# A change to a kernel

A Trainium2 kernel in Tile for eight cores. Each change is traced through the code before it is run; then its result is given, and at the end why.

## The inputs

From the reference program:

~~~python
D_MODEL = 1024
BATCH = 1
SEQ = 512
DEPTH = 2
HEAD_DIM = 64
ATT_HEADS = 6
CONV_GROUPS = 4
RWKV_HEADS = 6
ATT_W = ATT_HEADS * HEAD_DIM
CONV_W = CONV_GROUPS * HEAD_DIM
RWKV_W = RWKV_HEADS * HEAD_DIM
D_MIX = ATT_W + CONV_W + RWKV_W
DIFF_HALF = HEAD_DIM // 2
CONV_K = 3
DECAY_LORA = 64
ICLR_LORA = 64
GATE_LORA = 128
RWKV_SPLITS = (RWKV_W, RWKV_W, RWKV_W, DECAY_LORA, ICLR_LORA, GATE_LORA)
RWKV_COLS = 3 * RWKV_W + DECAY_LORA + ICLR_LORA + GATE_LORA
N_IN = 3 * ATT_W + 3 * CONV_W + RWKV_COLS
D_FF = 4 * D_MODEL
Q_BLOCK = 128
NORM_EPS = 1e-6
GN_EPS = 64e-5
kernel_name = 'hymba_diffattn_shortconv_rwkv7'
_drawn_inputs = setup_float32
def setup_float32(seed: int = 0) -> dict:
    key = jax.random.key(0)
    ks = iter(jax.random.split(key, 32))
    f32 = jnp.float32
    nrm = lambda shape, scale: jax.random.normal(next(ks), shape, f32) * scale
    uni = lambda shape: jax.random.uniform(next(ks), shape, f32)
    L = DEPTH
    return {
        'x': nrm((BATCH, SEQ, D_MODEL), 1.0),
        'norm_mix_g': 1.0 + nrm((L, D_MODEL), 0.02),
        'w_in': nrm((L, D_MODEL, N_IN), D_MODEL ** -0.5),
        'lam_q1': nrm((L, DIFF_HALF), 0.1),
        'lam_k1': nrm((L, DIFF_HALF), 0.1),
        'lam_q2': nrm((L, DIFF_HALF), 0.1),
        'lam_k2': nrm((L, DIFF_HALF), 0.1),
        'subln_g': 1.0 + nrm((L, HEAD_DIM), 0.02),
        'conv_w': nrm((L, CONV_K, CONV_W), CONV_K ** -0.5),
        'shift_mu': uni((L, RWKV_COLS)),
        'rwkv_w0': -6.0 + 5.0 * uni((L, RWKV_W)),
        'rwkv_w_up': nrm((L, DECAY_LORA, RWKV_W), 0.1 * DECAY_LORA ** -0.5),
        'rwkv_a0': nrm((L, RWKV_W), 0.1),
        'rwkv_a_up': nrm((L, ICLR_LORA, RWKV_W), 0.5 * ICLR_LORA ** -0.5),
        'rwkv_g_up': nrm((L, GATE_LORA, RWKV_W), GATE_LORA ** -0.5),
        'rwkv_k_k': 0.85 + nrm((L, RWKV_W), 0.02),
        'rwkv_k_a': 1.0 + nrm((L, RWKV_W), 0.02),
        'rwkv_r_k': nrm((L, RWKV_HEADS, HEAD_DIM), 0.1),
        'lnx_g': 1.0 + nrm((L, RWKV_W), 0.02),
        'lnx_b': nrm((L, RWKV_W), 0.02),
        'w_out': nrm((L, D_MIX, D_MODEL), D_MIX ** -0.5),
        'norm_mlp_g': 1.0 + nrm((L, D_MODEL), 0.02),
        'w_mlp_up': nrm((L, D_MODEL, D_FF), D_MODEL ** -0.5),
        'w_mlp_down': nrm((L, D_FF, D_MODEL), D_FF ** -0.5),
        'final_norm_g': 1.0 + nrm((D_MODEL,), 0.02),
    }
def setup_float32(seed=0):
    import zlib
    import numpy as np
    out = dict(_drawn_inputs(seed))
    spreads = {}
    factors = {'lam_q1': 4.0,
     'subln_g': 4.887,
     'rwkv_w_up': 8.0,
     'rwkv_a0': 3.852,
     'rwkv_k_k': 5.642,
     'rwkv_k_a': 6.025,
     'lnx_g': 8.0,
     'lnx_b': 7.828,
     'final_norm_g': 2.87}
    for name, (base, spread) in spreads.items():
        noise = np.random.default_rng([zlib.crc32(name.encode()), seed]).standard_normal(out[name].shape)
        drawn = base * np.exp(spread * noise) if base else spread * noise
        out[name] = __import__('jax').numpy.asarray(drawn.astype(out[name].dtype))
    for name, factor in factors.items():
        out[name] = (out[name] * factor).astype(out[name].dtype)
    return out
def setup_inputs():
    return {k: jnp.asarray(v).astype(jnp.bfloat16) for k, v in setup_float32(0).items()}
~~~

## The kernel

This version passes the check below. Parts that the changes do not touch are left out, as marked.

~~~python
import math
import numpy as np
import ml_dtypes
from concourse import bass, mybir
from concourse.replica_groups import get_dma_mask_from_physical, logical_to_physical_core_id
BF = mybir.dt.bfloat16
F32 = mybir.dt.float32
AF = mybir.ActivationFunctionType
OP = mybir.AluOpType
X = mybir.AxisListType.X
L = 2
T = 512
D = 1024
NK = 8
C1 = -math.exp(-0.5) * 0.5
EPS = 1e-6
GN_EPS = 64e-5
NEG = -1.0e30
GROUPS = [list(range(8))]
SET_B = "natural_log_exp_and_others"
SET_A = "exp_and_others"
def input_shard_spec():
    return {
        "w_mlp_up": (None, None, ("core_a", "core_b", "hbm")),
        "w_mlp_down": (None, ("core_a", "core_b", "hbm"), None),
    }
def _consts():
    i = np.arange(128)
    same = (i[:, None] // 64) == (i[None, :] // 64)
# ... lines 30 to 32 left out
    def put(name, a):
        cols[name] = (sum(p.shape[1] for p in parts), a.shape[1])
        parts.append(np.asarray(a, np.float32))
# ... lines 36 to 54 left out
def kernel(tc, ins, outs):
    nc = tc.nc
    V, S, G, PE = nc.vector, nc.scalar, nc.gpsimd, nc.tensor
# ... lines 58 to 72 left out
    ):
        def ps(shape, dt=F32):
            return pp.tile(shape, dt, name="ps", tag="ps")
        def psq(shape, dt=F32):
            return pq.tile(shape, dt, name="psq", tag="psq")
        NOSYNC = mybir.DependencyInfo(mybir.DependencyClass.NoSync, mybir.DependencyReason.DATA)
        def after(later, earlier):
            tc.add_manual_dep(later.ins, earlier.ins.name, NOSYNC, reason="act table order")
        tabs = {"cur": None, "tail": []}
        def table(name):
            t = S.preload_act_table_set(name)
            for e in tabs["tail"]:
                after(t, e)
            tabs["cur"], tabs["tail"] = t, []
            return t
        def act(*a, **k):
            ins_ = S.activation(*a, **k)
            after(ins_, tabs["cur"])
            tabs["tail"].append(ins_)
            return ins_
        xt = [ap.tile([128, D], BF, name=f"xt{t}") for t in range(4)]
        for t in range(4):
            nc.sync.dma_start(out=xt[t][:], in_=ins["x"][0, t * 128:(t + 1) * 128, :])
        cta = cp.tile([128, 384], BF, name="cta")
        ctb = cp.tile([128, cc_np.shape[1] - 384], BF, name="ctb")
        nc.scalar.dma_start(out=cta[:], in_=const_dram[:, 0:384])
        def con(name):
            o, n = cc_cols[name]
            return cta[:, o:o + n] if o < 384 else ctb[:, o - 384:o - 384 + n]
        class Params:
            def __init__(self, nm, n):
                self.t = cp.tile([n, 128], BF, name="prow" + nm)
                self.n, self.nm, self.row = 0, nm, {}
            def rows(self, name, n):
                self.row[name] = self.n
                self.n += n
                return self.t[self.row[name]:self.n, :]
            def dup(self, name, src):
                r = self.rows(name, L)
                G.dma_start(out=r.rearrange("l (d c) -> l d c", d=2), in_=src.unsqueeze(1).broadcast_to([L, 2, 64]))
            def finish(self):
                n = self.n
                p = ps([128, 128], BF)
                PE.transpose(p[:, 0:n], self.t[0:n, :], con("ident")[0:n, 0:n])
                self.p = cp.tile([128, n], F32, name="prm" + self.nm)
                V.tensor_copy(self.p[:], p[:, 0:n])
            def derive(self, nm, mul, add):
                o = cp.tile([128, self.n], F32, name=nm + self.nm)
                V.tensor_scalar(o[:], self.p[:], mul, add, op0=OP.mult, op1=OP.add)
                return o
        def h_tiles(l):
            ts = [ap.tile([128, 2, T + 2], BF, name=f"hT{i}_{l}", tag=f"hT{i}") for i in range(4)]
            for t in ts:
                G.memset(t[:, :, 0:2], 0.0)
            return ts
        h = h_tiles(0)
        PG, PA, PB = Params("g", 16), Params("a", 18), Params("b", 36)
        mu = ins["shift_mu"]
        G.dma_start(out=PG.rows("gmix", 16), in_=ins["norm_mix_g"].rearrange("l (k p) -> (l k) p", p=128))
        G.dma_start(out=PA.rows("mu_lora", L), in_=mu[:, 1152:1280])
        for j, nm in enumerate(("mu_r", "mu_k", "mu_v")):
            PA.dup(nm, mu[:, bass.ds(hd * 64 + 384 * j, 64)])
        for nm in ("k_k", "w0", "a0", "k_a"):
            PA.dup(nm, ins["rwkv_" + nm][:, bass.ds(hd * 64, 64)])
        PA.dup("r_k", ins["rwkv_r_k"].rearrange("l h d -> l (h d)")[:, bass.ds(hd * 64, 64)])
        G.dma_start(out=PB.rows("mu_g", L), in_=mu[:, 1280:1408])
        for nm in ("lnx_g", "lnx_b"):
            PB.dup(nm, ins[nm][:, bass.ds(hd * 64, 64)])
        PB.dup("subln", ins["subln_g"][:, :])
        G.dma_start(out=PB.rows("conv", 12), in_=ins["conv_w"].rearrange("l j (c p) -> (l j c) p", p=128))
        G.dma_start(out=PB.rows("gmlp", 16), in_=ins["norm_mlp_g"].rearrange("l (k p) -> (l k) p", p=128))
        lamt = cp.tile([128, 4, L, 32], BF, name="lamt")
        A0, R0 = 0, 1920
        SP = nc.sync
        def load_a(l):
            w = {}
            wv = w_in[l].rearrange("(k p) n -> p k n", p=128)
            w["in"] = wp.tile([128, NK, 512], BF, name=f"w_in{l}", tag="w_in")
# ... lines 151 to 153 left out
            w["lup"] = wp.tile([128, 64], BF, name=f"lup{l}")
# ... lines 155 to 163 left out
            w["gup"] = wp.tile([128, 384], BF, name=f"gup{l}")
            SP.dma_start(out=w["gup"][:], in_=ins["rwkv_g_up"][l])
            w["cg"] = wp.tile([128, NK, 896], BF, name=f"w_cg{l}", tag="w_cg")
# ... lines 167 to 169 left out
        def load_b(l, w, gate=None):
            w["out"] = wp.tile([128, 8, D], BF, name=f"w_out{l}", tag="w_out")
            w["up"] = wp.tile([128, NK, 512], BF, name=f"w_up{l}", tag="w_up")
            w["down"] = wp.tile([128, 4, D], BF, name=f"w_down{l}", tag="w_down")
# ... lines 174 to 184 left out
        xo = ap.tile([64, D], BF, name="xo")
        nc.sync.dma_start(out=xo[:], in_=ins["x"][0][bass.ds(pid * 64, 64), :])
        load_b(0, w)
        biases = cp.tile([128, 3], F32, name="biases")
# ... lines 189 to 191 left out
        b_eps, b_gn, b_kk = biases[:, 0:1], biases[:, 1:2], biases[:, 2:3]
        ident, onesbd = con("ident"), con("onesbd")
        identf = cp.tile([128, 128], F32, name="identf")
        gfin = cp.tile([64, D], BF, name="gfin")
        SP.dma_start(out=gfin[:], in_=ins["final_norm_g"][:].partition_broadcast(64))
        table(SET_B)
        ssq = kp.tile([128, 2, 4], F32, name="ssq")
        junk = [ap.tile([128, 512], BF, name="junk", tag=f"junk{i}") for i in range(2)]
        fill = kp.tile([128, 512], BF, name="fill")
        V.memset(fill[:], 1.0)
        warm = ps([128, 512])
        for _ in range(14):
# ... lines 204 to 209 left out
        rs0 = kp.tile([128, 4], F32, name="rs0")
        act(rs0[:], ssq[:, 0], AF.Ln, scale=1.0 / D, bias=b_eps)
        act(rs0[:], rs0[:], AF.Exp, scale=-0.5)
        dg = [kp.tile([128, 128], BF, name=f"dg{t}") for t in range(4)]
# ... lines 214 to 230 left out
        def par(name, i, t=None):
            P = next(q for q in (PG, PA, PB) if name in q.row)
            c = P.row[name] + i
            return (P.p if t is None else t)[:, c:c + 1]
        def par_omu(name, i):
            return par(name, i, omu["a" if name in PA.row else "b"])
        def gcols(gname, l):
            P = next(q for q in (PG, PA, PB) if gname in q.row)
            c = P.row[gname] + l * NK
            return P.p[:, c:c + NK].unsqueeze(2).broadcast_to([128, NK, 64])
        def inv_rms(x_res, power):
            sq = kp.tile([128, NK, 64], BF, name="sq")
            sp = psq([128, 64])
            for i in range(4):
                S.activation(sq[:, 2 * i:2 * i + 2], x_res[:, 2 * i:2 * i + 2], AF.Square)
                for k in range(2 * i, 2 * i + 2):
                    PE.matmul(sp[:], lhsT=con("ones"), rhs=sq[:, k, :], start=k == 0, stop=k == NK - 1)
            r = kp.tile([128, 64], F32, name="rstd")
            act(r[:], sp[:], AF.Ln, scale=1.0 / D, bias=b_eps)
            act(r[:], r[:], AF.Exp, scale=power)
            return r, sq
        def norm_to(x_res, gname, l, dst):
            xg = kp.tile([128, NK, 64], F32, name="xg")
            for i in range(4):
                V.tensor_mul(xg[:, 2 * i:2 * i + 2], x_res[:, 2 * i:2 * i + 2], gcols(gname, l)[:, 2 * i:2 * i + 2])
            r, sq = inv_rms(x_res, -0.5)
            n = NK // len(dst)
            for i in range(len(dst)):
                V.tensor_mul(dst[i][:], xg[:, n * i:n * i + n], r[:].unsqueeze(1).broadcast_to([128, n, 64]))
            return sq
        def keep_warm(rhs, n):
            p = ps([128, rhs.shape[-1]])
            for _ in range(n):
                PE.matmul(p[:], lhsT=con("ones"), rhs=rhs, start=True, stop=True)
        zf = cp.tile([128, 256], BF, name="zf")
        V.memset(zf[:], 0.0)
        def spin(n, last):
            for _ in range(n):
                for q in range(2):
                    qs = slice(q * 64, q * 64 + 64)
                    after(PE.matmul(op_[qs, 256:512], lhsT=con("ones")[qs, 0:64], rhs=zf[qs, :], start=False, stop=True,
                                    skip_group_check=True), last)
        def allgather(dst, src, view, repeat="R p k t -> S p k (R t)"):
            with tc.collective(replica_groups=GROUPS, shared_outs=[d[:] for d in dst], sems=len(dst)) as c:
                for i in range(len(dst)):
                    inc = c.remote_dma_broadcast_einops(view(dst[i]), src[i][:], remote_sem=c.sems[i],
                                                        repeat=repeat)
                    c.wait_inc(c.sems[i], inc, acquire=[dst[i][:]])
        for l in range(L):
            if l > 0:
                h = h_tiles(l)
                hn = [kp.tile([128, 2, 64], BF, name=f"hn{i}") for i in range(4)]
# ... lines 283 to 285 left out
            table(SET_A)
            def hk(k, c0, n):
                return h[k // 2][:, k % 2, c0:c0 + n]
            def mixed(p, nm, dst, dve=False):
                tmp = k2.tile([128, 256], F32, name="mixtmp")
                if dve:
                    V.tensor_scalar(tmp[:], p[:, 0:256], par(nm, l), 0.0, op0=OP.mult, op1=OP.add)
                else:
                    S.activation(tmp[:], p[:, 0:256], AF.Copy, scale=par(nm, l))
                V.scalar_tensor_tensor(dst, p[:, 1:257], par_omu(nm, l), tmp[:], op0=OP.mult, op1=OP.add)
            projs = []
            def proj_fold(c0):
                p = ps([128, 257])
                for k in range(NK):
                    for hf in range(2):
                        projs.append(PE.matmul(p[hf * 64:hf * 64 + 64, :], lhsT=w["in"][:, k, c0:c0 + 64],
                                               rhs=hk(k, 1 + 256 * hf, 257), start=k == 0, stop=k == NK - 1))
                return p
            op_ = po.tile([128, 512], F32, name="op_")
            PE.matmul(op_[:, 256:512], lhsT=con("ones"), rhs=zf[:], start=True, stop=True)
            zk = kp.tile([128, 256], BF, name="zk")
            zr = kp.tile([128, 256], BF, name="zr")
            zv = kp.tile([128, 256], BF, name="zv")
            zl = kp.tile([128, 512], BF, name="zl")
            th = kp.tile([64, 512], BF, name="th")
# ... lines 311 to 320 left out
            zkk = kp.tile([128, 256], BF, name="zkk")
            V.tensor_scalar(zkk[:], zk[:], par("k_k", l), 0.0, op0=OP.mult, op1=OP.add)
            sqk = kp.tile([128, 256], BF, name="sqk")
# ... lines 324 to 331 left out
            tw = kp.tile([128, 256], F32, name="tw")
            tw_i = act(tw[:], wps[:], AF.Tanh, scale=0.5, bias=par("w0", l, hpr))
            ta = kp.tile([128, 256], BF, name="ta")
# ... lines 335 to 338 left out
            ssm = kp.tile([128, 256], F32, name="ssm")
            V.tensor_scalar_max(ssm[:], ssp[:], 1e-24)
            act(ssm[:], ssm[:], AF.Ln, scale=float(2 ** 20))
            nkk = kp.tile([128, 256], BF, name="nkk")
            nkk_i = act(nkk[:], ssm[:], AF.Exp, scale=-0.5, bias=b_kk)
            pr, pv = proj_fold(64), proj_fold(128)
            ho = [kp.tile([128, 2, 66], BF, name=f"ho{i}") for i in range(4)]
# ... lines 346 to 350 left out
            tw1 = kp.tile([128, 256], F32, name="tw1")
            V.tensor_scalar(tw1[:], tw[:], 1.0, 0.0, op0=OP.add, op1=OP.add)
            cs = kp.tile([128, 256], F32, name="cs")
            V.tensor_tensor_scan(cs[:], con("reset"), tw1[:], 0.0, op0=OP.mult, op1=OP.add)
            din = kp.tile([128, 4, 66], BF, name="din")
            G.memset(din[:, :, 0:2], 1.0)
            cs4 = cs[:].rearrange("p (c t) -> p c t", c=4)
            dinv = kp.tile([128, 256], BF, name="dinv")
            dinv_i = act(dinv[:], cs[:], AF.Exp, scale=-C1)
            after(dinv_i, nkk_i)
            after(act(din[:, :, 2:66], cs4, AF.Exp, scale=C1), dinv_i)
            dc = kp.tile([128, 4], F32, name="dc")
            act(dc[:], cs4[:, :, 63], AF.Exp, scale=C1)
            dx = kp.tile([128, 4], F32, name="dx")
            G.tensor_copy(dx[0:64, :], dc[0:64, :])
            for i in range(2):
                G.tensor_copy(dx[64:128, 2 * i:2 * i + 2], dc[64:128, 2 - 2 * i:4 - 2 * i])
            idx_ = kp.tile([128, 64], F32, name="idx_")
            G.tensor_scalar(idx_[:], con("id64"), dx[:, 2:3], 0.0, op0=OP.mult, op1=OP.add)
            av = kp.tile([128, 256], BF, name="av")
            V.tensor_scalar(av[:], ta[:], 0.5, 0.5, op0=OP.mult, op1=OP.add)
            kkn = kp.tile([128, 256], BF, name="kkn")
            V.tensor_mul(kkn[:], zkk[:], nkk[:])
            bt = kp.tile([128, 256], BF, name="bt")
            V.tensor_mul(bt[:], kkn[:], av[:])
            be = kp.tile([128, 256], BF, name="be")
            V.tensor_mul(be[:], bt[:], dinv[:])
            kr = kp.tile([128, 3, 4, 64], BF, name="kr")
            G.tensor_copy(kr[:, 2], con("id64").unsqueeze(1).broadcast_to([128, 4, 64]))
            V.tensor_mul(kr[:, 0], kkn[:].rearrange("p (c t) -> p c t", c=4), din[:, :, 1:65])
            n4x = kp.tile([128, 2, 2, 2, 64], BF, name="n4x")
            nn_ = kp.tile([128, 2, 2, 64], BF, name="nn_")
            pbq = kp.tile([128, 3, 2, 2, 64], BF, name="pbq")
            pns = []
            for hf in range(2):
                hs = slice(hf * 64, hf * 64 + 64)
                pn = ps([128, 2, 2, 64])
                for j in range(2):
                    for q in range(2):
                        c4, qs = j * 2 + q, slice(q * 64, q * 64 + 64)
                        ts = slice(c4 * 64, c4 * 64 + 64)
                        PE.matmul(pn[qs, 0, j, :], lhsT=be[hs, ts], rhs=kr[hs, 0, c4, :], start=True, stop=True)
                        pn_last = PE.matmul(pn[qs, 1, j, :], lhsT=kr[hs, 0, c4, :], rhs=be[hs, ts], start=True, stop=True)
                V.tensor_mul(n4x[:, :, :, hf, :], pn[:], con("m4").rearrange("p (a c) -> p a c", a=2).unsqueeze(2)
                             .broadcast_to([128, 2, 2, 64]))
                pns.append(pn)
            for hf in range(2):
                V.tensor_mul(nn_[:, :, hf, :], pns[hf][:, 1], con("mN").unsqueeze(1).broadcast_to([128, 2, 64]))
            def g4(m):
                return m.unsqueeze(1).broadcast_to([128, 4, 64])
            pT, bT, qT_ = (pbq[:, i].rearrange("p j h c -> p (j h) c") for i in range(3))
            nN = nn_[:].rearrange("p j h c -> p (j h) c")
            n4t, n4 = (n4x[:, i].rearrange("p j h c -> p (j h) c") for i in range(2))
            def quad(nm, *lead):
                return kp.tile([128, *lead, 4, 64], BF, name=nm)
            def qmm(o, g0, *pairs):
                for i in range(2):
                    for n, (lhsT, rhs) in enumerate(pairs):
                        for q in range(2):
                            qs = slice(q * 64, q * 64 + 64)
                            m = PE.matmul(o[qs, i], lhsT=ident[qs, qs] if lhsT is None else lhsT[qs, g0 + i, :],
                                      rhs=rhs[qs, g0 + i], start=n == 0, stop=n == len(pairs) - 1, skip_group_check=True)
                return m
            def evac(hh, dst, src):
                (V.tensor_copy if hh else S.copy)(dst, src)
            n4p = quad("n4p", 2)
            V.tensor_add(n4p[:].rearrange("p a g c -> p (a g) c"), n4x[:].rearrange("p a j h c -> p (a j h) c"),
                         con("id64").unsqueeze(1).broadcast_to([128, 8, 64]))
            z16, z64 = quad("z16"), quad("z64")
            G.tensor_mul(z16[:], nN, g4(con("z16")))
            z64_i = G.tensor_mul(z64[:], nN, g4(con("z64")))
            km = kp.tile([128, 256], BF, name="km")
            V.tensor_scalar(km[:], ta[:], par("k_a", l, hpr), par("k_a", l, omh), op0=OP.mult, op1=OP.add)
            kd = kp.tile([128, 256], BF, name="kd")
            V.tensor_mul(kd[:], zk[:], km[:])
            kh = kp.tile([128, 256], BF, name="kh")
            V.tensor_mul(kh[:], kd[:], dinv[:])
            mixed(pr, "mu_r", zr[:])
            V.tensor_mul(kr[:, 1], zr[:].rearrange("p (c t) -> p c t", c=4), din[:, :, 2:66])
            mixed(pv, "mu_v", zv[:])
            vp = psq([128, 4, 64])
            for t in range(4):
                for k in range(NK):
                    after(PE.matmul(vp[:, t, :], lhsT=hk(k, 2 + t * 128, 128), rhs=w["in"][:, k, 448:512],
                                    start=k == 0, stop=k == NK - 1), pn_last)
            qT = kp.tile([64, T], BF, name="qT")
            kT = kp.tile([64, T], BF, name="kT")
            S.activation(qT[:], qkp[0:64, :], AF.Copy, scale=32 ** -0.5)
            S.copy(kT[:], qkp[64:128, :])
            va = kp.tile([128, 4, 64], BF, name="va")
            S.copy(va[:], vp[:])
            def scores(i):
                nk = (i + 1) * 128
                qs = slice(i * 128, nk)
                sums = k2.tile([128, 2], F32, name="sums")
                nm = k2.tile([128, 2], F32, name="nm")
                probs = []
                sps = [psq([128, T]) for _ in range(2)]
                for n in range(2):
                    PE.matmul(sps[n][:, qs], lhsT=ident, rhs=con("causal"), start=True, stop=False, skip_group_check=True)
                for n in range(2):
                    rs = slice(n * 32, n * 32 + 32)
                    PE.matmul(sps[n][:, 0:nk], lhsT=qT[rs, qs], rhs=kT[rs, 0:nk], start=False, stop=True,
                              skip_group_check=True)
                for n in range(2):
                    sp = sps[n]
                    V.tensor_reduce(nm[:, n:n + 1], sp[:, 0:nk], axis=X, op=OP.max, negate=True)
                    e = k2.tile([128, T], BF, name=f"prob{n}")
                    act(e[:, 0:nk], sp[:, 0:nk], AF.Exp, bias=nm[:, n:n + 1], accum_out=sums[:, n:n + 1])
                    probs.append(e)
                return i, sums, probs
            def weighted(i, sums, probs):
                nk = (i + 1) * 128
                rc = k2.tile([128, 2], F32, name="rc")
                V.reciprocal(rc[:], sums[:])
                V.tensor_mul(rc[:, 1:2], rc[:, 1:2], nlam[:, l:l + 1])
                dd = [k2.tile([128, 128], BF, name=f"dd{n}") for n in range(2)]
                for n in range(2):
                    (G if n else V).tensor_scalar(dd[n][:], ident, rc[:, n:n + 1], 0.0, op0=OP.mult, op1=OP.add)
                tp = psq([128, T])
                for kb in range(i + 1):
                    ks = slice(kb * 128, kb * 128 + 128)
                    PE.matmul(tp[:, ks], lhsT=probs[0][:, ks], rhs=dd[0][:], start=True, stop=False)
                    PE.matmul(tp[:, ks], lhsT=probs[1][:, ks], rhs=dd[1][:], start=False, stop=True)
                pt = k2.tile([128, T], BF, name="pt")
                S.copy(pt[:, 0:nk], tp[:, 0:nk])
                hf = i // 2
                for kb in range(i + 1):
                    PE.matmul(op_[hf * 64:hf * 64 + 64, (i % 2) * 128:(i % 2) * 128 + 128], lhsT=va[:, kb, :],
                              rhs=pt[:, kb * 128:kb * 128 + 128], start=kb == 0, stop=kb == i)
            def conv_gate():
                cs_ = kp.tile([128, 7, 66], F32, name="cgs")
                S.copy(cs_[:], cgp[:])
                zz = kp.tile([128, 2, 66], F32, name="zz")
                after(G.tensor_mul(zz[:], cs_[:, 2:4], cs_[:, 4:6]), z64_i)
                conv = kp.tile([128, 2, 64], BF, name="conv")
                cys = [kp.tile([128, 2, 64], F32, name=f"cy{jj}") for jj in range(3)]
                for jj in range(3):
                    c0 = PB.row["conv"] + (l * 3 + jj) * 2
                    G.tensor_mul(cys[jj][:], zz[:, :, jj:jj + 64], PB.p[:, c0:c0 + 2].unsqueeze(2).broadcast_to([128, 2, 64]))
                G.tensor_add(cys[0][:], cys[0][:], cys[1][:])
                G.tensor_add(cys[0][:], cys[0][:], cys[2][:])
                G.tensor_mul(conv[:], cys[0][:], cs_[:, 0:2, 2:66])
                zg = kp.tile([128, 64], F32, name="zg")
                V.tensor_scalar(zg[:], cs_[:, 6, 1:65], par("mu_g", l), 0.0, op0=OP.mult, op1=OP.add)
                V.scalar_tensor_tensor(zg[:], cs_[:, 6, 2:66], par_omu("mu_g", l), zg[:], op0=OP.mult, op1=OP.add)
                act(zg[:], zg[:], AF.Exp, scale=-1.0)
                V.tensor_scalar(zg[:], zg[:], 1.0, 0.0, op0=OP.add, op1=OP.add)
                sg = kp.tile([128, 64], BF, name="sg")
                V.reciprocal(zg[:], zg[:])
                V.tensor_copy(sg[:], zg[:])
                return sg, conv
            cgp = psq([128, 7, 66])
            def conv_proj(last, *ms):
                for m in ms:
                    for k in range(NK):
                        m_ = PE.matmul(cgp[:, m, :], lhsT=w["cg"][:, k, m * 128:m * 128 + 128], rhs=ho[k // 2][:, k % 2, :],
                                  start=k == 0, stop=k == NK - 1)
                        after(m_, last)
            sqt, x4, mm_, mp2 = quad("sqt"), quad("x4", 2), quad("mm_", 2), quad("mp2", 2)
            x16t, m6, m6s = quad("x16t"), quad("m6", 2), quad("m6s")
            r0, r1, wu = (kp.tile([128, 4, 128], BF, name=nm) for nm in ("r0", "r1", "wu"))
            HH = [(hh, 2 * hh, slice(2 * hh, 2 * hh + 2)) for hh in range(2)]
            for hh, g0, gs in HH:
                p = ps([128, 2, 64])
                last = qmm(p, g0, (n4, n4t))
                S.copy(sqt[:, gs], p[:])
            conv_proj(last, 0, 1, 2, 3)
            for hh, g0, gs in HH:
                p = ps([128, 2, 2, 64])
                qmm(p[:, 0], g0, (n4p[:, 1], sqt))
                last = qmm(p[:, 1], g0, (sqt, n4p[:, 1]))
                V.tensor_add(x4[:, :, gs], p[:], n4p[:, :, gs])
            a3 = scores(3)
            conv_proj(last, 4)
            for hf in range(2):
                hs = slice(hf * 64, hf * 64 + 64)
                pa = ps([128, 3, 2, 64])
                for j in range(2):
                    for q in range(2):
                        c4, qs = j * 2 + q, slice(q * 64, q * 64 + 64)
                        ts = slice(c4 * 64, c4 * 64 + 64)
                        PE.matmul(pa[qs, 0, j, :], lhsT=be[hs, ts], rhs=kr[hs, 1, c4, :], start=True, stop=True)
                        PE.matmul(pa[qs, 1:3, j, :], lhsT=kh[hs, ts], rhs=kr[hs, 0:2, c4, :], start=True, stop=True)
                V.tensor_mul(pbq[:, :, :, hf, :], pa[:], con("mPBQ").rearrange("p (a c) -> p a c", a=3).unsqueeze(2)
                             .broadcast_to([128, 3, 2, 64]))
            if l > 0:
                load_b(l, w, kh)
            for hh, g0, gs in HH:
                p = ps([128, 2, 2, 64])
                qmm(p[:, 0], g0, (z16, x4[:, 0]))
                last = qmm(p[:, 1], g0, (x4[:, 0], z16))
                evac(hh, mm_[:, :, gs], p[:])
            spin(2, last)
            tkp = ps([128, 3, 2, 128], BF)
            for i, src in ((0, None), (1, be), (2, kh)):
                for j in range(2):
                    in_ = kr[:, 0, 2 * j:2 * j + 2, :].rearrange("p c t -> p (c t)") if i == 0 else src[:, j * 128:j * 128 + 128]
                    PE.transpose(tkp[:, i, j, :], in_, ident)
            rr = kp.tile([128, 4, 128], BF, name="rr")
            S.activation(rr[:, :, 0:64], tkp[:, 0].rearrange("p j (h c) -> p (j h) c", h=2), AF.Copy, scale=-1.0)
            bkt = kp.tile([128, 2, 4, 64], BF, name="bkt")
            S.copy(bkt[:].rearrange("p a g c -> p (a g c)"), tkp[:, 1:3].rearrange("p a j c -> p (a j c)"))
            vtp = ps([128, 2, 128])
            for j in range(2):
                PE.matmul(vtp[:, j, :], lhsT=zv[:, j * 128:j * 128 + 128], rhs=con("center"), start=True, stop=True)
            vt = quad("vt")
            S.copy(vt[:], vtp[:].rearrange("p j (h c) -> p (j h) c", h=2))
            conv_proj(last, 5, 6)
            for hh, g0, gs in HH:
                p = ps([128, 2, 2, 64])
                qmm(p[:, 0], g0, (mm_[:, 1], mm_[:, 0]))
                last = qmm(p[:, 1], g0, (None, x4[:, 1]), (mm_[:, 0], x4[:, 1]))
                evac(hh, mp2[:, :, gs], p[:])
            spin(2, last)
            for hh, g0, gs in HH:
                p = ps([128, 2, 64])
                qmm(p, g0, (bT, vt))
                S.copy(rr[:, gs, 64:128], p[:])
            if l == 0:
                PB.finish()
                G.tensor_copy(identf[:], ident)
                omu["b"] = PB.derive("omu", -1.0, 1.0)
                lp = cp.tile([128, 2, L, 32], F32, name="lp")
                G.tensor_mul(lp[:, 0], lamt[:, 0], lamt[:, 1])
                G.tensor_mul(lp[:, 1], lamt[:, 2], lamt[:, 3])
                ls = cp.tile([128, 2, L], F32, name="ls")
                V.reduce_sum(ls[:].rearrange("p a l -> p (a l)"), lp[:].rearrange("p a l d -> p (a l) d"), axis=X)
                le = cp.tile([128, 2, L], F32, name="le")
                S.activation(le[:], ls[:], AF.Exp)
                nlam = cp.tile([128, L], F32, name="nlam")
                V.tensor_sub(nlam[:], le[:, 1], le[:, 0])
                sub_g = cp.tile([128, L], F32, name="sub_g")
                for y in range(L):
                    li = 0.8 - 0.6 * math.exp(-0.3 * y)
                    V.tensor_scalar(nlam[:, y:y + 1], nlam[:, y:y + 1], -li, 0.0, op0=OP.add, op1=OP.add)
                    V.tensor_scalar(sub_g[:, y:y + 1], par("subln", y), 1.0 - li, 0.0, op0=OP.mult, op1=OP.add)
            a2 = scores(2)
            for hh, g0, gs in HH:
                p = ps([128, 2, 64])
                last = qmm(p, g0, (None, x4[:, 0]), (x4[:, 1], mm_[:, 0]), (mp2[:, 1], mp2[:, 0]))
                evac(hh, x16t[:, gs], p[:])
            spin(2, last)
            for hh, g0, gs in HH:
                p = ps([128, 2, 2, 64])
# ... lines 596 to 598 left out
                p = ps([128, 2, 128])
                last = qmm(p, g0, (x16t, rr))
                evac(1 - hh, r0[:, gs], p[:])
            spin(2, last)
            for hh, g0, gs in HH:
                p = ps([128, 2, 64])
                qmm(p, g0, (m6[:, 1], m6[:, 0]))
                evac(hh, m6s[:, gs], p[:])
                p = ps([128, 2, 128])
                last = qmm(p, g0, (None, r0), (m6[:, 0], r0))
                evac(1 - hh, r1[:, gs], p[:])
            spin(2, last)
            for hh, g0, gs in HH:
                p = ps([128, 2, 128])
                last = qmm(p, g0, (None, r1), (m6s, r1))
                evac(hh, wu[:, gs], p[:])
            spin(2, last)
            sg, conv = conv_gate()
            wk, uv = wu[:, :, 0:64], wu[:, :, 64:128]
            gm = kp.tile([128, 2, 2, 2, 64], BF, name="gm")
            nn = kp.tile([128, 2, 2, 64], F32, name="nn")
            yi = kp.tile([128, 2, 2, 64], F32, name="yi")
            mgs, mns = [], []
            for _ in range(2):
                mgs.append(ps([128, 320]))
                mns.append(ps([128, 2, 2, 64]))
            mxp = mgs[0][:, 256:320]
            mgs = [m[:, 0:256].rearrange("p (i j t) -> p i j t", i=2, j=2) for m in mgs]
            for g in range(4):
                j, hs = g // 2, slice((g % 2) * 64, (g % 2) * 64 + 64)
                for o, i, a, b, st, sp in ((mgs, 1, wk, bkt[:, 0], True, True), (mns, 0, bkt[:, 1], vt, True, False),
                                           (mns, 0, bkt[:, 0], uv, False, True), (mgs, 0, wk, pT, True, True),
                                           (mns, 1, vt, qT_, True, False), (mns, 1, uv, pT, False, True)):
                    jo = j ^ (g % 2) if o is mns and i == 0 else j
                    for q in range(2):
                        qs = slice(q * 64, q * 64 + 64)
                        PE.matmul(o[q][hs, i, jo, :], lhsT=a[qs, g, :], rhs=b[qs, g, :], start=st, stop=sp,
                                  skip_group_check=True)
                if g in (1, 2):
                    PE.matmul(mxp[hs, :], lhsT=bkt[0:64, 0, g, :], rhs=wk[0:64, g, :], start=True, stop=True,
                              skip_group_check=True)
            kr12 = kr[:, 1:3].rearrange("p i (j q) t -> p i j q t", j=2)
            st = kp.tile([128, 4, 64], BF, name="st")
            G.memset(st[0:64, 0, :], 0.0)
            nb = kp.tile([128, 64], BF, name="nb")
            mx = kp.tile([128, 64], BF, name="mx")
            V.scalar_tensor_tensor(mx[:], mxp, dx[:, 2:3], idx_[:], op0=OP.mult, op1=OP.add)
            S.activation(st[0:64, 1, :], mns[0][0:64, 0, 0, :], AF.Copy, scale=dx[0:64, 0:1])
            S.activation(nb[:], mns[0][:, 0, 1, :], AF.Copy, scale=dx[:, 2:3])
# ... lines 648 to 656 left out
            A, B = slice(0, 64), slice(64, 128)
            npr = kp.tile([128, 64], BF, name="npr")
            wpr = kp.tile([128, 64], BF, name="wpr")
            x45 = kp.tile([128, 64], BF, name="x45")
            n46 = kp.tile([128, 64], F32, name="n46")
            w46 = kp.tile([128, 64], BF, name="w46")
            def smm(o, lhsT, rhs):
                return PE.matmul(o, lhsT=lhsT, rhs=rhs, start=True, stop=True, skip_group_check=True)
            def sev(dst, src, hs, x, add):
                V.scalar_tensor_tensor(dst, src, dx[hs, x:x + 1], add, op0=OP.mult, op1=OP.add)
            pa_, pb_ = ps([128, 2, 64]), ps([128, 2, 64])
            smm(pa_[A, 0], mt[A, 0, 1], st[A, 1])
# ... lines 669 to 671 left out
            smm(pb_[B, 0], mt[B, 0, 1], nb[B])
            last = smm(pb_[B, 1], mt[B, 0, 1], mx[B])
            sev(st[A, 2], pa_[A, 0], A, 1, nn[A, 0, 1])
            S.copy(wpr[:], pa_[:, 1])
            sev(npr[:], pb_[:, 0], slice(0, 128), 3, nn[:, 1, 1])
            S.activation(x45[B], pb_[B, 1], AF.Copy, scale=dx[B, 3:4])
            spin(1, last)
            pa_, pb_ = ps([128, 2, 64]), ps([128, 2, 64])
            smm(pa_[A, 0], wpr[A], st[A, 2])
            smm(pb_[A, 0], mt[A, 1, 0], st[A, 2])
            smm(pb_[B, 0], mt[B, 1, 0], npr[B])
            last = smm(pb_[B, 1], x45[B], mt[B, 1, 0])
            sev(st[B, 0], pa_[A, 0], A, 3, npr[A])
            S.copy(w46[B], pb_[B, 1])
            sev(n46[B], pb_[B, 0], B, 0, nn[B, 0, 0])
            sev(st[A, 3], pb_[A, 0], A, 2, nn[A, 1, 0])
            spin(1, last)
            pa_ = ps([128, 3, 64])
            smm(pa_[B, 0], mt[B, 0, 0], st[B, 0])
            smm(pa_[B, 1], wpr[B], st[B, 0])
            smm(pa_[B, 2], w46[B], st[B, 0])
            sev(st[B, 1], pa_[B, 0], B, 2, nn[B, 1, 0])
            sev(st[B, 2], pa_[B, 1], B, 3, npr[B])
            sev(st[B, 3], pa_[B, 2], B, 0, n46[B])
            weighted(*a3)
            a1 = scores(1)
            weighted(*a2)
            a0 = scores(0)
            weighted(*a1)
            rk = kp.tile([128, 256], BF, name="rk")
            G.tensor_mul(rk[:], zr[:], kd[:])
            G.tensor_scalar(rk[:], rk[:], par("r_k", l), 0.0, op0=OP.mult, op1=OP.add)
            bop = ps([128, 256])
            PE.matmul(bop[:], lhsT=onesbd, rhs=rk[:], start=True, stop=True)
            bv = kp.tile([128, 256], F32, name="bv")
            V.tensor_mul(bv[:], bop[:], zv[:])
            bv2 = kp.tile([128, 256], F32, name="bv2")
            G.tensor_scalar(bv2[:], bv[:], par("lnx_b", l), 0.0, op0=OP.add, op1=OP.add)
            yps = ps([128, 4, 64])
            for c in range(4):
                for hf in range(2):
                    hs = slice(hf * 64, hf * 64 + 64)
                    PE.matmul(yps[hs, c, :], lhsT=st[hs, c, :], rhs=gT[hs, c // 2, c % 2, :], start=True, stop=True,
                              skip_group_check=True)
            weighted(*a0)
            ysb = kp.tile([128, 256], F32, name="ysb")
            V.tensor_add(ysb[:], yps[:].rearrange("p c t -> p (c t)"), yi[:].rearrange("p j q t -> p (j q t)"))
            ysq = kp.tile([128, 256], BF, name="ysq")
            ysq_i = S.activation(ysq[:], ysb[:], AF.Square)
            vrp = ps([128, 256])
            PE.matmul(vrp[:], lhsT=onesbd, rhs=ysq[:], start=True, stop=True)
            yr = kp.tile([128, 256], F32, name="yr")
            act(yr[:], vrp[:], AF.Ln, scale=1.0 / 64, bias=b_gn)
            act(yr[:], yr[:], AF.Exp, scale=-0.5)
            yg = kp.tile([128, 256], F32, name="yg")
            V.tensor_scalar(yg[:], ysb[:], par("lnx_g", l), 0.0, op0=OP.mult, op1=OP.add)
            V.tensor_mul(yg[:], yg[:], yr[:])
            send = kp.tile([128, T], BF, name="send")
            for hf in range(2):
                hs = slice(hf * 64, hf * 64 + 64)
                V.tensor_add(send[64:128, hf * 256:hf * 256 + 256], yg[hs, :], bv2[hs, :])
            osq = kp.tile([128, 256], BF, name="osq")
            after(S.activation(osq[:], op_[:, 0:256], AF.Square), ysq_i)
            og = kp.tile([128, 256], BF, name="og")
            after(S.activation(og[:], op_[:, 0:256], AF.Copy, scale=sub_g[:, l:l + 1]), ysq_i)
            ovp = psq([128, 256])
            PE.matmul(ovp[:], lhsT=onesbd, rhs=osq[:], start=True, stop=True)
            orr = kp.tile([128, 256], BF, name="orr")
            orl = kp.tile([128, 256], F32, name="orl")
            act(orl[:], ovp[:], AF.Ln, scale=1.0 / 64, bias=b_eps)
            act(orr[:], orl[:], AF.Exp, scale=-0.5)
            for hf in range(2):
                hs = slice(hf * 64, hf * 64 + 64)
                V.tensor_mul(send[0:64, hf * 256:hf * 256 + 256], og[hs, :], orr[hs, :])
            gtp = psq([128, 6, 64])
            for s in range(6):
                PE.matmul(gtp[64:128, s, :], lhsT=w["gup"][:, s * 64:s * 64 + 64], rhs=sg[:], start=True, stop=True)
            keep_warm(og[:], 9)
            gate = kp.tile([128, 6, 64], BF, name="gate")
            V.tensor_copy(gate[64:128], gtp[64:128])
            if l == 0:
                res = ap.tile([128, NK, 64], F32, name="res0")
                rp = psq([128, NK, 64], BF)
                for k in range(NK):
                    PE.transpose(rp[:, k, :], xo[:, k * 128:(k + 1) * 128], ident[0:64, 0:64])
                V.tensor_copy(res[:], rp[:])
            w_next = load_a(l + 1) if l + 1 < L else None
            recv = ap.tile([128, 8, 64], BF, name=f"recv{l}")
            with tc.collective(replica_groups=GROUPS, shared_outs=[recv[:]], sems=1) as c:
                inc = c.remote_dma_broadcast_einops(recv[:], send[:].rearrange("p (s t) -> p s t", s=8),
                                                    remote_sem=c.sems[0], rearrange="R p S t -> S p R t")
                c.wait_inc(c.sems[0], inc, acquire=[recv[:]])
            xps = [psq([128, 2, 64]) if i < 3 else ps([128, 2, 64]) for i in range(4)]
            V.tensor_mul(recv[64:128, 0:6, :], recv[64:128, 0:6, :], gate[64:128])
            res1 = ap.tile([128, NK, 64], F32, name=f"resm{l}")
            hm = [kp.tile([128, 2, 64], BF, name=f"hm{i}") for i in range(4)]
            for i in range(4):
                for s in (6, 7, 0, 1, 2, 3, 4, 5):
                    for m in range(2):
                        ms = slice((i * 2 + m) * 128, (i * 2 + m) * 128 + 128)
                        PE.matmul(xps[i][:, m, :], lhsT=w["out"][:, s, ms],
                                  rhs=recv[:, s, :] if s < 6 else conv[:, s - 6, :],
                                  start=s == 6 and m == 0, stop=s == 5, skip_group_check=True)
                V.tensor_add(res1[:, 2 * i:2 * i + 2], xps[i][:], res[:, 2 * i:2 * i + 2])
                hm_i = V.tensor_mul(hm[i][:], res1[:, 2 * i:2 * i + 2], gcols("gmlp", l)[:, 2 * i:2 * i + 2])
            hM = [ap.tile([128, 2, T], BF, name=f"hM{i}_{l}", tag=f"hM{i}") for i in range(4)]
# ... lines 778 to 780 left out
            else:
                res1t = ap.tile([64, D], F32, name="res1t")
                rsq = kp.tile([64, D], BF, name="yq")
                r2t = kp.tile([64, 2], F32, name="r2t")
                for i in range(2):
                    rtp = psq([64, 512])
                    for k in range(4):
                        PE.transpose(rtp[:, k * 128:k * 128 + 128], res1[:, i * 4 + k, :], identf[:])
                    V.tensor_copy(res1t[:, i * 512:i * 512 + 512], rtp[:])
                    S.activation(rsq[:, i * 512:i * 512 + 512], res1t[:, i * 512:i * 512 + 512], AF.Square,
                                 accum_out=r2t[:, i:i + 1])
                V.tensor_add(r2t[:, 0:1], r2t[:, 0:1], r2t[:, 1:2])
                act(r2t[:, 0:1], r2t[:, 0:1], AF.Ln, scale=1.0 / D, bias=b_eps[0:64])
                act(r2t[:, 0:1], r2t[:, 0:1], AF.Exp, scale=-1.0)
                fall = [wp.tile([64, 7, 512], BF, name=f"fall{i}", tag="w_out" if i else "w_cg") for i in range(2)]
                for i in range(2):
                    after(V.memset(fall[i][:], 0.0), hm_i)
            hid = [kp.tile([128, T], BF, name=f"hid{m}") for m in range(4)]
# ... lines 799 to 804 left out
            for m in range(4):
                rl = k2.tile([128, T], BF, name="rl")
# ... lines 807 to 809 left out
            part = [ap.tile([128, 8, len(b), 64], BF, name=f"part{i}_{l}", tag=f"part{i}") for i, b in enumerate(blocks)]
            rcv = [ap.tile([128, 8, len(b), 64], BF, name=f"rcv{i}_{l}", tag=f"rcv{i}") for i, b in enumerate(blocks)]
            with tc.collective(replica_groups=GROUPS, shared_outs=[r[:] for r in rcv], sems=len(blocks)) as cx:
                for i, b in enumerate(blocks):
                    for m, mb in enumerate(b):
# ... lines 815 to 822 left out
                        elif mb % 2:
                            V.tensor_copy(part[i][:, :, m, :], src)
                        else:
                            S.copy(part[i][:, :, m, :], src)
                    inc = cx.remote_dma_broadcast_einops(rcv[i][:].rearrange("p r m t -> p r (m t)"),
# ... lines 828 to 830 left out
            if l + 1 < L:
                res2 = ap.tile([128, NK, 64], F32, name=f"resf{l}")
                for i, b in enumerate(blocks):
# ... lines 834 to 838 left out
                    sc = k2.tile([128, n, 64], F32, name=f"sc{n}")
# ... lines 840 to 843 left out
        yy = wp.tile([64, 2, D], F32, name="yy", tag="w_in")
        y, yg2 = yy[:, 0], yy[:, 1]
        yq = kp.tile([64, D], BF, name="yq")
        yss = kp.tile([64, 5], F32, name="yss")
# ... lines 848 to 857 left out
        yr_ = kp.tile([64, 1], F32, name="yr_")
# ... lines 859 to 861 left out
        ft = [kp.tile([64, 512], BF, name=f"ft{i}") for i in range(2)]
# ... lines 863 to 884 left out
~~~

## The check

Each version is built for the chip and then run in the instruction-level simulator with its race detector on. The run must end, and the outputs must be finite and agree with the reference within bounds. A version can fail by a data race, a semaphore race, a deadlock, NaN or inf, wrong values, a read of memory that it has not written, or a refusal by the build. The simulator fills memory that was never written with NaN and refuses most reads of bytes that still belong to an earlier tile. Tile gives a tile its slot at its first write; tiles of one tag take their slots in the order in which the code first writes them, while other ready work may be reordered; a deadlock over slots is found when the kernel is built.

## Change 1, to the kernel above

~~~diff
--- before.py
+++ after.py
@@ -442,9 +442,21 @@
             def scores(i):
                 nk = (i + 1) * 128
                 qs = slice(i * 128, nk)
-                sums = k2.tile([128, 2], F32, name="sums")
+                sums = kp.tile([128, 2], F32, name=f"sums{i}")
                 nm = k2.tile([128, 2], F32, name="nm")
-                probs = []
+                probs = [kp.tile([128, nk], BF, name=f"prob{i}_{n}") for n in range(2)]
+                if i < 2:
+                    sp = psq([128, 2, 256])
+                    PE.matmul(sp[:, :, qs], lhsT=ident, rhs=con("causal").unsqueeze(1).broadcast_to([128, 2, 128]),
+                              start=True, stop=False, skip_group_check=True)
+                    for n in range(2):
+                        rs = slice(n * 32, n * 32 + 32)
+                        PE.matmul(sp[:, n, 0:nk], lhsT=qT[rs, qs], rhs=kT[rs, 0:nk], start=False, stop=True,
+                                  skip_group_check=True)
+                    V.tensor_reduce(nm[:], sp[:, :, 0:nk], axis=X, op=OP.max, negate=True)
+                    for n in range(2):
+                        act(probs[n][:], sp[:, n, 0:nk], AF.Exp, bias=nm[:, n:n + 1], accum_out=sums[:, n:n + 1])
+                    return i, sums, probs
                 sps = [psq([128, T]) for _ in range(2)]
                 for n in range(2):
                     PE.matmul(sps[n][:, qs], lhsT=ident, rhs=con("causal"), start=True, stop=False, skip_group_check=True)
@@ -455,9 +467,7 @@
                 for n in range(2):
                     sp = sps[n]
                     V.tensor_reduce(nm[:, n:n + 1], sp[:, 0:nk], axis=X, op=OP.max, negate=True)
-                    e = k2.tile([128, T], BF, name=f"prob{n}")
-                    act(e[:, 0:nk], sp[:, 0:nk], AF.Exp, bias=nm[:, n:n + 1], accum_out=sums[:, n:n + 1])
-                    probs.append(e)
+                    act(probs[n][:], sp[:, 0:nk], AF.Exp, bias=nm[:, n:n + 1], accum_out=sums[:, n:n + 1])
                 return i, sums, probs
             def weighted(i, sums, probs):
                 nk = (i + 1) * 128
@@ -466,7 +476,7 @@
                 V.tensor_mul(rc[:, 1:2], rc[:, 1:2], nlam[:, l:l + 1])
                 dd = [k2.tile([128, 128], BF, name=f"dd{n}") for n in range(2)]
                 for n in range(2):
-                    (G if n else V).tensor_scalar(dd[n][:], ident, rc[:, n:n + 1], 0.0, op0=OP.mult, op1=OP.add)
+                    V.tensor_scalar(dd[n][:], ident, rc[:, n:n + 1], 0.0, op0=OP.mult, op1=OP.add)
                 tp = psq([128, T])
                 for kb in range(i + 1):
                     ks = slice(kb * 128, kb * 128 + 128)
@@ -612,7 +622,8 @@
                 p = ps([128, 2, 128])
                 last = qmm(p, g0, (None, r1), (m6s, r1))
                 evac(hh, wu[:, gs], p[:])
-            spin(2, last)
+            a1 = scores(1)
+            a0 = scores(0)
             sg, conv = conv_gate()
             wk, uv = wu[:, :, 0:64], wu[:, :, 64:128]
             gm = kp.tile([128, 2, 2, 2, 64], BF, name="gm")
@@ -693,43 +704,42 @@
             sev(st[B, 1], pa_[B, 0], B, 2, nn[B, 1, 0])
             sev(st[B, 2], pa_[B, 1], B, 3, npr[B])
             sev(st[B, 3], pa_[B, 2], B, 0, n46[B])
-            weighted(*a3)
-            a1 = scores(1)
-            weighted(*a2)
-            a0 = scores(0)
-            weighted(*a1)
-            rk = kp.tile([128, 256], BF, name="rk")
-            G.tensor_mul(rk[:], zr[:], kd[:])
-            G.tensor_scalar(rk[:], rk[:], par("r_k", l), 0.0, op0=OP.mult, op1=OP.add)
-            bop = ps([128, 256])
-            PE.matmul(bop[:], lhsT=onesbd, rhs=rk[:], start=True, stop=True)
-            bv = kp.tile([128, 256], F32, name="bv")
-            V.tensor_mul(bv[:], bop[:], zv[:])
-            bv2 = kp.tile([128, 256], F32, name="bv2")
-            G.tensor_scalar(bv2[:], bv[:], par("lnx_b", l), 0.0, op0=OP.add, op1=OP.add)
             yps = ps([128, 4, 64])
             for c in range(4):
                 for hf in range(2):
                     hs = slice(hf * 64, hf * 64 + 64)
                     PE.matmul(yps[hs, c, :], lhsT=st[hs, c, :], rhs=gT[hs, c // 2, c % 2, :], start=True, stop=True,
                               skip_group_check=True)
-            weighted(*a0)
             ysb = kp.tile([128, 256], F32, name="ysb")
             V.tensor_add(ysb[:], yps[:].rearrange("p c t -> p (c t)"), yi[:].rearrange("p j q t -> p (j q t)"))
             ysq = kp.tile([128, 256], BF, name="ysq")
             ysq_i = S.activation(ysq[:], ysb[:], AF.Square)
             vrp = ps([128, 256])
             PE.matmul(vrp[:], lhsT=onesbd, rhs=ysq[:], start=True, stop=True)
-            yr = kp.tile([128, 256], F32, name="yr")
-            act(yr[:], vrp[:], AF.Ln, scale=1.0 / 64, bias=b_gn)
-            act(yr[:], yr[:], AF.Exp, scale=-0.5)
-            yg = kp.tile([128, 256], F32, name="yg")
+            yr = kp.tile([128, 256], BF, name="yr")
+            yl = kp.tile([128, 256], F32, name="yl")
+            act(yl[:], vrp[:], AF.Ln, scale=1.0 / 64, bias=b_gn)
+            act(yr[:], yl[:], AF.Exp, scale=-0.5)
+            weighted(*a3)
+            weighted(*a2)
+            weighted(*a1)
+            weighted(*a0)
+            rk = kp.tile([128, 256], BF, name="rk")
+            G.tensor_mul(rk[:], zr[:], kd[:])
+            G.tensor_scalar(rk[:], rk[:], par("r_k", l), 0.0, op0=OP.mult, op1=OP.add)
+            bop = ps([128, 256])
+            PE.matmul(bop[:], lhsT=onesbd, rhs=rk[:], start=True, stop=True)
+            bv = kp.tile([128, 256], BF, name="bv")
+            V.tensor_mul(bv[:], bop[:], zv[:])
+            V.tensor_scalar(bv[:], bv[:], par("lnx_b", l), 0.0, op0=OP.add, op1=OP.add)
+            yg = kp.tile([128, 256], BF, name="yg")
+            yb = kp.tile([128, 256], BF, name="yb")
             V.tensor_scalar(yg[:], ysb[:], par("lnx_g", l), 0.0, op0=OP.mult, op1=OP.add)
-            V.tensor_mul(yg[:], yg[:], yr[:])
+            V.tensor_mul(yb[:], yg[:], yr[:])
             send = kp.tile([128, T], BF, name="send")
             for hf in range(2):
                 hs = slice(hf * 64, hf * 64 + 64)
-                V.tensor_add(send[64:128, hf * 256:hf * 256 + 256], yg[hs, :], bv2[hs, :])
+                V.tensor_add(send[64:128, hf * 256:hf * 256 + 256], yb[hs, :], bv[hs, :])
             osq = kp.tile([128, 256], BF, name="osq")
             after(S.activation(osq[:], op_[:, 0:256], AF.Square), ysq_i)
             og = kp.tile([128, 256], BF, name="og")
~~~

### Trace

1. The diff in its order.
   - `scores`: `sums` moves from `k2` to `kp` under the name `sums{i}`. `probs` becomes two `kp` tiles `prob{i}_{n}` of shape [128, nk].
   - `scores` for i < 2: a new branch with one psq tile `sp` [128, 2, 256] fp32, one broadcast causal matmul, two score matmuls, one reduce and two Exps.
   - `scores` for i = 2, 3: the Exps write `probs[n][:]`.
   - `weighted`: both `dd` tiles are made on V.
   - After `wu`: `spin(2, last)` goes; `scores(1)` and `scores(0)` move there, ahead of `conv_gate()`.
   - After the state chain: the four `weighted` calls are gathered after `yr`. `rk`, `bop` and `bv` come later; `bv2` goes; `yl` and `yb` are new; `yr`, `yg` and `bv` turn BF.

2. Probabilities. For i = 0..3, nk is 128, 256, 384, 512, so `prob{i}_{n}` takes 2 × 2 × 1280 = 5120 bytes per partition for one kp buffer. The two `prob{n}` tiles of 1024 bytes in `k2` go, once per k2 buffer. In the tail, 4 × 1024 bytes (`yr`, `yg`, `bv`, `bv2`) become 512 × 4 + 1024 = 3072. The pool counts are left out, so no total can be formed; growth is small. Does `weighted` read past a tile? It reads `probs[n][:, ks]` for kb ≤ i, so the last column is nk. Every column is written by `act(probs[n][:], ...)`. In range.

3. Bits in the new branch. The tile is 2 × 256 × 4 = 2048 bytes, exactly one bank. The causal matmul, with start=True, writes columns qs of both halves: for i = 1, columns 128:256 and 384:512. It clears the bank's bits on all four quadrants. The n = 0 matmul then writes 0:256 with start=False: 0:128 have clear bits and are overwritten, 128:256 are set and are added to. The n = 1 matmul does likewise on 256:384 and 384:512, which n = 0 never wrote. For i = 0 only 0:128 and 256:384 are used and read. One start for both groups on disjoint columns is the idiom that the Trainium skill's PSUM page allows, so the numbers would be right.

4. Operands there. The stride-0 rhs is [128, 2, 128], 256 columns, within 512, and the output has matching dims. The reduce over [128, 2, nk] along X gives [128, 2], the shape of `nm`. `nm[:, n:n+1]` and `sums[:, n:n+1]` are fp32 columns. These are sound.

5. Which array rows do the two score matmuls use? `rs = slice(n * 32, n * 32 + 32)`, so n = 0 contracts partitions 0:32 (row tile 0) and n = 1 contracts 32:64 (row tile 32). The outputs are `sp[:, 0, 0:nk]` and `sp[:, 1, 0:nk]`: all 128 partitions, both in the single 2 KiB bank of `sp`. Different columns do not help, since the hazard goes by bank and quadrant, not by address.

6. Does anything hold the second back? Both are on PE, adjacent in the loop, with no data dependence: columns 0:nk against 256:256+nk. The Trainium skill's TensorE page has matmuls on distinct row groups run concurrently, starting about 4 ns apart, although they start and complete in program order. Its PSUM page says that different row tiles may not access one bank at the same time, that software must synchronise them, and that such a pair raises PSUM_COLLISION, at 4 or more fp32 columns per matmul. Here each has 128 or 256 columns. Tile gives two TensorE instructions queue order only, which does not cover row tiles. So the pair overlaps in all four quadrants of one bank.

7. Could the layout of the earlier version have had the same pair? It had `sps = [psq([128, T]) for _ in range(2)]`: the n = 0 and n = 1 tiles are 2 KiB each, hence two banks. The unchanged branch for i = 2, 3 keeps this. Elsewhere, `mgs` and `mns` have one tile per q, because `o[q][hs, ...]` takes operands from rows qs. The `pn` and `pa` tiles are one per hf, the row half. In `qmm`, `spin` and `yps` the row half equals the output half, so the quadrants differ. In every printed place the row halves that would share a quadrant are kept in separate banks; the new `sp` is the exception.

8. Does the leading causal matmul separate them? It uses 128 rows and stands before both. Nothing stands between n = 0 and n = 1. The collision stays open, in `scores(1)` and `scores(0)`, in both layers.

9. Slots. `cgp` holds a psq slot until the copy in `conv_gate`, now behind `scores(1)` and `scores(0)`. Could that cycle? `cgp` is fully written by `conv_proj(last, 5, 6)`, before a2, and a2's two tiles already came ahead of `conv_gate`. The new branch needs one tile per call instead of two, and each is freed by its own Exps, which depend only on PE and V work. The pq buffer count is left out, but no cycle shows in the printed lines.

10. Removed spin and moved `weighted`. `spin` writes only zeros into `op_[:, 256:512]`, and no result depends on it. The `weighted` calls write columns 0:256 after all remaining spins, each group with its own start, sequential per block. `op_` is read afterwards by `osq` and `og`. The `dd` tiles on V read `ident` and fp32 `rc`, both written earlier. This closes.

11. Tail values. `yl` takes Ln and `yr` takes Exp of it; `yb` = yg·yr, with `yg` = ysb·lnx_g. `bv` = bop·zv, then plus lnx_b in place, elementwise on the same bytes, the same formula as `bv2`. `send` is BF already, so the extra bf16 roundings are of the size it carries. `yb[hs]` and `bv[hs]` start in the same quadrant. `rk` reads `zr` and `kd`, written long before.

12. Weighing. Space, slots, bits and arithmetic show no fault. The one fault is the adjacent pair from row tiles 0 and 32 writing one bank in all quadrants with no wait, which the machine would meet at the first `scores(1)`. The remaining doubt is whether the simulator's detector reports two PE writes as a bank conflict. The forecast is a data race of the PSUM bank kind.

Verdict before the run: it fails with a data race (chance of passing: 22 in 100).

### Result

The version failed with a data race.

~~~text
concourse.bass_interp.WorkerRaceCondition: Worker process crashed during simulation: 1 (exit code 1), 2 (exit code 1), 3 (exit code 1), 4 (exit code 1), 5 (exit code 1), 6 (exit code 1), 7 (exit code 1), 8 (exit code 1)
Worker 1 raised bass_rust.PsumBankConflict: PSUM bank conflict (core 0): PE WRITE(psq_925) and the earlier PE WRITE(psq_925) both use PSUM bank 5, partitions 0-31, and nothing orders them: the earlier instruction is PE instruction #890 and engine PE is only synchronized with PE instructions through #848. PSUM collision: two Tensor Engine matmuls from different row tiles (stationary operands at SBUF partitions 0 and 32, tiling mode 32x128) write the same PSUM bank quadrant (partitions 0-127 and 0-127) without ordering. The PE array runs different row tiles of one tiling mode concurrently; on tr [cut]
Prior Instruction I-927 :  PE Matmult out=[dt.float32@psq_925_set:[[512, 128], [1, 256]]] in=[dt.bfloat16@kT_540_set:[[512, 32], [1, 256]], dt.bfloat16@qT_539_set+128:[[512, 32], [1, 128]]] start_tensor_calc=False stop_tensor_calc=True tile_size=(32, 128) tile_position=(0, 0) ldweights=False  layer=timed_kernel
Current Instruction I-928 :  PE Matmult out=[dt.float32@psq_925_set+256:[[512, 128], [1, 256]]] in=[dt.bfloat16@kT_540_set+16384:[[512, 32], [1, 256]], dt.bfloat16@qT_539_set+16512:[[512, 32], [1, 128]]] start_tensor_calc=False stop_tensor_calc=True tile_size=(32, 128) tile_position=(32, 0) ldweights=False  update:S[PE_88]+=2 layer=timed_kernel
Prior Instruction Traceback:
File "kernel.py", line 625, in kernel
a1 = scores(1)
File "kernel.py", line 454, in scores
PE.matmul(sp[:, n, 0:nk], lhsT=qT[rs, qs], rhs=kT[rs, 0:nk], start=False, stop=True,
~~~

## Trying a fix

Steps 5 and 6 found it: I-927 (position (0, 0)) and I-928 (position (32, 0)) are the n = 0 and n = 1 matmuls of `scores(1)` into `psq_925`. Each n needs its own bank, as `sps` gives; `scores(0)` shares the branch.

~~~diff
--- before.py
+++ after.py
@@ -446,16 +446,4 @@
                 nm = k2.tile([128, 2], F32, name="nm")
                 probs = [kp.tile([128, nk], BF, name=f"prob{i}_{n}") for n in range(2)]
-                if i < 2:
-                    sp = psq([128, 2, 256])
-                    PE.matmul(sp[:, :, qs], lhsT=ident, rhs=con("causal").unsqueeze(1).broadcast_to([128, 2, 128]),
-                              start=True, stop=False, skip_group_check=True)
-                    for n in range(2):
-                        rs = slice(n * 32, n * 32 + 32)
-                        PE.matmul(sp[:, n, 0:nk], lhsT=qT[rs, qs], rhs=kT[rs, 0:nk], start=False, stop=True,
-                                  skip_group_check=True)
-                    V.tensor_reduce(nm[:], sp[:, :, 0:nk], axis=X, op=OP.max, negate=True)
-                    for n in range(2):
-                        act(probs[n][:], sp[:, n, 0:nk], AF.Exp, bias=nm[:, n:n + 1], accum_out=sums[:, n:n + 1])
-                    return i, sums, probs
                 sps = [psq([128, T]) for _ in range(2)]
                 for n in range(2):
~~~

Every `scores` call then writes row tiles 0 and 32 into two live tiles, so into two banks. The new risk is slots: `scores(1)` and `scores(0)` take two psq tiles each while `cgp` waits for `conv_gate`. `scores(3)` and `scores(2)` already need two beside `cgp`, and their Exps free them, so no cycle follows. SBUF is unchanged. The bf16 tail, never reached by the failing run, remains the main doubt about values. Chance of passing: 88 in 100.

The patched version passed the check.

The run confirms that two `sps` tiles per call end the conflict, that the extra psq tiles cause no deadlock, and that the bf16 tail stays within bounds; the patched version was not run on a chip. It cures the fault and gives up, for blocks 0 and 1, the shared bank, the broadcast causal matmul and the single reduce. "Each n needs its own bank" is too strong: making the second matmul wait for the first to complete would also do. No other printed place needs mending.

## Why change 1 failed

The deciding rule, in the message and in the Trainium skill's PSUM page, is that different row tiles of one mode may not write one bank × quadrant unordered, and queue order does not count as order. Before the change, `sps = [psq([128, T]) for _ in range(2)]` gave each row tile its own bank.

A chip would be harmed: that page measured error 1004 for such pairs at 4 or more fp32 columns (this kernel on a chip: not run).

The trace in hindsight. The forecast was right. Steps 5 and 6 decided it, and step 7 found the protection in two `sps` tiles.

A side claim of step 9 is false. It says the Exps "depend only on PE and V work"; `act` also adds an edge to `tabs["cur"]`, a ScalarE table load, and `qT` and `kT` are written by ScalarE. Its finding of no cycle, like that of the fix, rested partly on the pq buffer count, which is left out; the patched version, with two psq tiles per call in the same places, built and passed.

The recounts of steps 2 and 3 hold: 5120 and 3072 bytes in step 2, 2048 bytes in step 3. The first result settles step 12's doubt whether two PE writes are reported, and the patched version's pass bears out step 11 on the tail values.

To carry over. When a change packs two matmul outputs into one PSUM tile, compare the start partitions of their operands: different row tiles of one tiling mode that write the same bank and quadrant need separate banks or quadrants, the same row tile, or an explicit order beyond the queue's, even for disjoint columns.
